# A change to a kernel

A Trainium2 kernel in raw Bass. Each change is traced through the code before it is run; then its result is given, and at the end why.

## The inputs

From the reference program:

~~~python
D_MODEL = 1024
BATCH = 1
SEQ = 256
DEPTH = 2
HEAD_DIM = 64
N_HEADS_A = 4
N_HEADS_B = 6
N_HEADS_C = 6
WIDTH_A = N_HEADS_A * HEAD_DIM
WIDTH_B = N_HEADS_B * HEAD_DIM
WIDTH_C = N_HEADS_C * HEAD_DIM
MIX_WIDTH = WIDTH_A + WIDTH_B + WIDTH_C
DIFF_DIM = HEAD_DIM // 2
ROPE_THETA = 500000.0
ROPE_FRACTION = 4
Q_BLOCK = 128
DILATED_CONFIGS = ((128, 1), (512, 4), (2048, 16))
SW_BLOCK = 64
GRID_W = 64
NA_ROWS_MAX = 8
NA_COLS = 16
D_FF_DENSE = 2816
N_EXPERTS = 8
TOP_K = 2
D_FF_EXPERT = 3584
N_DENSE = (DEPTH + 1) // 2
N_MOE = DEPTH // 2
DEEPNORM_ALPHA = (2 * DEPTH) ** 0.25
DEEPNORM_BETA = (8 * DEPTH) ** -0.25
LN_EPS = 1e-5
NEG = -1e30
kernel_name = 'hybrid_diff_dilated_natten_moe_encoder'
_drawn_inputs = setup_inputs
def setup_inputs(seed: int = 0) -> dict:
    key = jax.random.key(seed)
    ks = jax.random.split(key, 18)
    D = D_MODEL
    f32 = jnp.float32
    def nrm(k, shape, scale):
        return jax.random.normal(k, shape, f32) * scale
    col_scale = np.ones(3 * MIX_WIDTH, np.float32)
    off = 0
    for w in (WIDTH_A, WIDTH_B, WIDTH_C):
        col_scale[off + 2 * w: off + 3 * w] = DEEPNORM_BETA
        off += 3 * w
    return {
        'x': nrm(ks[0], (BATCH, SEQ, D), 1.0),
        'w_in': nrm(ks[1], (DEPTH, D, 3 * MIX_WIDTH), D ** -0.5) * jnp.asarray(col_scale),
        'w_out': nrm(ks[2], (DEPTH, MIX_WIDTH, D), MIX_WIDTH ** -0.5 * DEEPNORM_BETA),
        'beta_mix': 1.0 + nrm(ks[3], (DEPTH, MIX_WIDTH), 0.02),
        'diff_lambda': nrm(ks[4], (DEPTH, 4, DIFF_DIM), 0.1),
        'diff_norm_g': 1.0 + nrm(ks[5], (DEPTH, HEAD_DIM), 0.02),
        'na_rpb': nrm(ks[6], (DEPTH, N_HEADS_C, 2 * NA_ROWS_MAX - 1, 2 * NA_COLS - 1), 0.02),
        'ln1_g': 1.0 + nrm(ks[7], (DEPTH, D), 0.02),
        'ln1_b': nrm(ks[8], (DEPTH, D), 0.02),
        'ln2_g': 1.0 + nrm(ks[9], (DEPTH, D), 0.02),
        'ln2_b': nrm(ks[10], (DEPTH, D), 0.02),
        'ffn_w_gate': nrm(ks[11], (N_DENSE, D, D_FF_DENSE), D ** -0.5),
        'ffn_w_up': nrm(ks[12], (N_DENSE, D, D_FF_DENSE), D ** -0.5),
        'ffn_w_down': nrm(ks[13], (N_DENSE, D_FF_DENSE, D), D_FF_DENSE ** -0.5 * DEEPNORM_BETA),
        'moe_w_router': nrm(ks[14], (N_MOE, D, N_EXPERTS), D ** -0.5),
        'moe_w_gate': nrm(ks[15], (N_MOE, N_EXPERTS, D, D_FF_EXPERT), D ** -0.5),
        'moe_w_up': nrm(ks[16], (N_MOE, N_EXPERTS, D, D_FF_EXPERT), D ** -0.5),
        'moe_w_down': nrm(ks[17], (N_MOE, N_EXPERTS, D_FF_EXPERT, D), D_FF_EXPERT ** -0.5 * DEEPNORM_BETA),
    }
def setup_inputs(seed=0):
    import zlib
    import numpy as np
    out = dict(_drawn_inputs(seed))
    spreads = {}
    factors = {'beta_mix': 7.239, 'diff_lambda': 3.895, 'diff_norm_g': 8.0, 'na_rpb': 64.0}
    for name, (base, spread) in spreads.items():
        noise = np.random.default_rng([zlib.crc32(name.encode()), seed]).standard_normal(out[name].shape)
        drawn = base * np.exp(spread * noise) if base else spread * noise
        out[name] = __import__('jax').numpy.asarray(drawn.astype(out[name].dtype))
    for name, factor in factors.items():
        out[name] = (out[name] * factor).astype(out[name].dtype)
    return out
~~~

## The kernel

This version passes the check below. Parts that the changes do not touch are left out, as marked.

~~~python
from contextlib import ExitStack
import math
import numpy as np
import concourse.bass as bass
from concourse import mybir
P = 128
D = 1024
SEQ = 256
NT = SEQ // P
KT = D // P
DEPTH = 2
HD = 64
# ... lines 13 to 15 left out
DIFF = HD // 2
GRID_W, NA_ROWS, NA_COLS = 64, 8, 16
ROWS = SEQ // GRID_W
F_DENSE, F_EXP, NE = 2816, 3584, 8
# ... lines 20 to 25 left out
CW = 512
# ... lines 27 to 38 left out
NR = 6
NRE = 7
RUN = 3
NH = 3
IDLE_BANK = 2
UNIT = 2048
IN_CHUNKS = QKV // CW
U_IN = 2 * IN_CHUNKS
U_OUT = D // 256
FFN_W = [CW] * (F_DENSE // CW) + [F_DENSE % CW]
U_FFN_COL = [2] * (F_DENSE // CW) + [1]
U_FFN = 2 * sum(U_FFN_COL) + F_DENSE // 256
BASE_IN = [0, U_IN + U_OUT + U_FFN]
BASE_OUT = [b + U_IN for b in BASE_IN]
BASE_FFN = BASE_OUT[0] + U_OUT
BASE_MOE = BASE_OUT[1] + U_OUT
WIDE = 2 * CW
NCH = 1 + (F_EXP - CW) // WIDE
PARTS = [2] + [4] * (NCH - 1)
HALVES_OF = [1] + [2] * (NCH - 1)
COL_AT = [0] + [CW + c * WIDE for c in range(NCH - 1)]
TILE_AT = [a // P for a in COL_AT]
GROUPS_TO = [2 * sum(HALVES_OF[0:c]) for c in range(NCH + 1)]
# ... lines 62 to 68 stand in the diff
def interleaved(n_l, n_s):
    larges = [("L", i) + u for i in range(n_l) for u in expert_units()]
    smalls = [("S", i) + u for i in range(n_s) for u in expert_units()]
    if not larges:
        return smalls
    order, done, pause = [], 0, False
    for k, unit in enumerate(larges):
        order.append(unit)
        if unit[2:4] == ("down", N_DOWN - 2):
# ... lines 78 to 90 left out
TRIO, PAIR, REST = interleaved(2, 3), interleaved(1, 1), interleaved(0, 1)
U_TRIO, U_PAIR, U_REST = len(TRIO), len(PAIR), len(REST)
DUMMY = NE
AT_KEY, AT_LARGE, AT_TRIO, AT_PAIR, AT_REST = 24, 48, 49, 50, 51
# ... lines 95 to 104 left out
LARGE_AT = {name: [u for u, unit in enumerate(units) if unit[0] == "L"]
            for name, units in (("trio", TRIO), ("pair", PAIR), ("rest", REST))}
def load_order(units):
    large = [u for u, unit in enumerate(units) if unit[0] == "L"]
    free_at = {u: large[o - AHEAD] if o >= AHEAD else o - AHEAD for o, u in enumerate(large)}
    return sorted(range(len(units)), key=lambda u: (free_at.get(u, u), u))
LOADS = {name: load_order(units) for name, units in (("trio", TRIO), ("pair", PAIR), ("rest", REST))}
LOAD_OF = {name: [order.index(u) for u in range(len(order))] for name, order in LOADS.items()}
assert all([(units[u][0], units[u][2:]) for u in LOADS[name][0:FIRST_UNITS]]
           == [(units[0][0], v) for v in expert_units()[0:FIRST_UNITS]]
           for name, units in (("trio", TRIO), ("pair", PAIR), ("rest", REST)))
# ... lines 116 to 121 stand in the diff
for _name, _w in (("ident", P), ("iota", P), ("before", P), ("ones", P), ("lower", NE * NE),
                  ("bias_b", NT * SEQ), ("mask_c", GRID_W), ("cos_a", NT * 8), ("sin_a", NT * 4),
                  ("cos_b", NT * 16), ("sin_b", NT * 8), ("minus_half", NT)):
    TABLE[_name] = (_at, _w)
# ... lines 126 to 159 left out
def encoder(nc, x, w_in, w_out, beta_mix, diff_lambda, diff_norm_g, na_rpb, ln1_g, ln1_b, ln2_g, ln2_b,
            ffn_w_gate, ffn_w_up, ffn_w_down, moe_w_router, moe_w_gate, moe_w_up, moe_w_down, table, out):
    ctx = ExitStack()
    with ctx:
        def sb(name, shape, dt=F32, scope=None):
            return (scope or ctx).enter_context(nc.sbuf_tensor(name, shape, dt))
        def sem(name):
            return ctx.enter_context(nc.semaphore(name))
        raw = sb("raw", [P, NR, UNIT])
# ... lines 169 to 174 left out
        acc = sb("acc", [P, NT, D])
# ... lines 176 to 179 left out
        stats = sb("stats", [P, NT, 12])
        mean_var = sb("mean_var", [P, NT, 2])
        var_eps = sb("var_eps", [P, NT])
        rstd = sb("rstd", [P, NT])
# ... lines 184 to 213 left out
        with ExitStack() as s:
            raw_last = sb("raw_last", [P, UNIT], scope=s)
            hT_hi = sb("hT_hi", [P, F_EXP // P, SEQ], F32R, scope=s)
            hT_lo = sb("hT_lo", [P, F_EXP // P, SEQ], F32R, scope=s)
# ... lines 218 to 233 left out
            first = sb("first", [P, NT, NE], scope=s)
# ... lines 235 to 252 left out
        def const(name, *shape):
            o, w = TABLE[name]
            v = tab[:, o:o + w]
            if len(shape) == 2:
                v = v.rearrange("p (a b) -> p a b", b=shape[1])
            return v
# ... lines 259 to 263 left out
        raw_in = [sem(f"raw_in{i}") for i in range(NR)]
# ... lines 265 to 292 left out
        gb_last = sem("gb_last")
# ... lines 294 to 303 left out
        var_ready = sem("var_ready")
        rstd_ready = sem("rstd_ready")
# ... lines 306 to 345 left out
        g_in = sem("g_in")
        selT_psum = sem("selT_psum")
        selT_in = sem("selT_in")
        y_in = sem("y_in")
# ... lines 350 to 360 stand in the diff
            return raw[:, PIECE_SLOT:PIECE_SLOT + NE // 2, :].rearrange("p s n -> p (s n)")[:, bass.ds(e, PIECE)]
        def small_out(units):
            return 2 if units is REST else 6
        def large_before(units):
            return [sum(1 for unit in units[0:u] if unit[0] == "L") for u in range(len(units))]
        def scatter_units(units, i):
            end = units.index(("S", i, "down", N_DOWN - 1, 0))
            spots = [u for u in range(end + 1, len(units)) if units[u][0] == "L" and units[u][2:4] != ("down", N_DOWN - 2)]
            spots = [min(u, len(units) - 1) for u in (spots + [len(units)] * 2)[0:2]]
# ... lines 370 to 376 stand in the diff
            return kind != "down" and part == PARTS[c] - 1
        def hidden_group(kind, c, part):
            if kind == "gate" and c > 0:
                before, i = c - 1, part
            elif kind == "down":
# ... lines 382 to 391 left out
        def additions(units):
            adds = []
# ... lines 394 to 399 left out
        def added_at(units, who, i, q):
            return [a[1:] for a in additions(units)].index((who, i, q)) + 1
# ... lines 402 to 466 left out
        def _(sp):
            def load_tokens(tt):
                sp.dma_start(xtok[:, tt, :], x[0, tt * P:(tt + 1) * P, :]).then_inc(x_in[tt], 16)
            def load(n, src):
                if n >= NR:
                    sp.wait_ge(lo_done, n - NR + 1)
# ... lines 473 to 487 left out
            for l in range(DEPTH):
# ... lines 489 to 496 left out
                if l == 0:
                    cols = ffn_units(U_FFN_COL)
# ... lines 499 to 503 left out
            for e in range(NE):
                sp.wait_ge(lo_done, BASE_OUT[1] + e // 2 + 1)
                sp.dma_start(raw[:, PIECE_SLOT + e // 2, (e % 2) * PIECE:(e % 2 + 1) * PIECE].rearrange("p (k n) -> p k n", n=CW),
                             moe_w_gate[0, e, 0:PIECE // CW * P, 0:CW].rearrange("(k p) n -> p k n", p=P)).then_inc(pieces_in, 16)
# ... lines 508 to 550 left out
            sp.wait_ge(lo_done, BASE_MOE - NR + 1)
# ... lines 552 to 570 left out
            with sp.If(n_rest > 0):
                with sp.Fori(0, n_rest) as i:
                    expert_loads(REST, LOADS["rest"], 0, sp.snap(n_large + n_trio * 3 + n_pair + i),
                                 sp.snap(n_trio * U_TRIO + n_pair * U_PAIR + i * U_REST), 0, sp.snap(n_trio + n_pair + i))
            sp.wait_ge(unit_used, sp.snap(n_trio * U_TRIO + n_pair * U_PAIR + n_rest * U_REST + (BASE_MOE + LAST_LOAD_USED)))
# ... lines 576 to 591 stand in the diff
            nc.gpsimd.memset(half_a[:], -0.5).then_inc(half_set, 1)
            def lambda_table(l):
                pool.dma_start(lam_in[:], diff_lambda[l:l + 1].broadcast_to([P, 4, DIFF])).then_inc(small_in, 16)
            def small_tables():
                pool.dma_start(gain_a[:], diff_norm_g.unsqueeze(0).broadcast_to([P, DEPTH, HD])).then_inc(small_in, 16)
# ... lines 597 to 616 left out
            def inverse_roots(ln, split=None):
                for tt in range(NT):
                    if tt == 1 and split is not None:
                        pool.wait_ge(ln_done, ln * NT + 1)
                        pool.wait_ge(lo_done, split)
                        pool.wait_ge(hi_done, split + 1)
                        nc.gpsimd.tensor_tensor(w_lo[:, split % NH, :], raw[:, split % NR, :],
                                                w_hi[:, split % NH, :].bitcast(F32), ALU.subtract).then_inc(lo_done, 1)
                    n = ln * NT + tt + 1
                    pool.wait_ge(var_ready, n)
                    nc.gpsimd.tensor_tensor(rstd[:, tt:tt + 1], var_eps[:, tt:tt + 1],
                                            const("minus_half")[:, 0:1], ALU.pow).then_inc(rstd_ready, 1)
            def norm_rows(ln, g, b, l):
                if ln:
# ... lines 631 to 645 stand in the diff
                padded_rows(l)
                lambda_table(l)
                if l == 0:
                    small_tables()
# ... lines 650 to 652 left out
                pool.dma_start(row[:], beta_mix[l:l + 1, :].broadcast_to([P, D])).then_inc(beta_in, 16)
# ... lines 654 to 657 left out
                    pool.wait_ge(half_set, 1)
                for qt in range(NT):
                    pool.wait_ge(ms_ready, NT * l + qt + 1)
                    nc.gpsimd.tensor_tensor(rms_a[:], ms_a[:], half_a[:], ALU.pow).then_inc(rms_ready, 1)
# ... lines 662 to 669 stand in the diff
            def split_hi(n):
                act.wait_ge(raw_in[n % NR], 16 * (n // NR + 1))
                if n >= NH:
                    act.wait_ge(unit_used, n - NH + 1)
                nc.scalar.activation(w_hi[:, n % NH, :], raw[:, n % NR, :], ACT.Copy).then_inc(hi_done, 1)
            HALVES = (slice(0, UNIT // 2), slice(UNIT // 2, UNIT))
            def first_split_hi(n):
                act.wait_ge(first_in, 16)
                nc.scalar.activation(w_hi[:, n % NH, HALVES[0]], raw[:, n % NR, HALVES[0]], ACT.Copy).then_inc(first_hi, 1)
                act.wait_ge(raw_in[0], 16)
                nc.scalar.activation(w_hi[:, n % NH, HALVES[1]], raw[:, n % NR, HALVES[1]], ACT.Copy).then_inc(hi_done, 1)
# ... lines 681 to 683 left out
            def transposed(rnd, tt):
                for half in range(2):
                    g = 2 * tt + half
                    act.wait_ge(t_psum, 4 * rnd + g + 1)
                    nc.scalar.activation(xT_hi[:, 4 * half:4 * half + 4, tt * P:(tt + 1) * P],
                                         bank[:, TOKEN_BANKS[g], :].rearrange("p (k t) -> p k t", t=P), ACT.Copy).then_inc(t_hi, 1)
            def qk_group(l, k):
                act.wait_ge(qk_psum, 8 * l + k + 1)
                nc.scalar.activation(qk_part(qk_hi, k), qk_psum_part(k), ACT.Copy).then_inc(qk_hi_in, 1)
            def merged_group(l, m):
                act.wait_ge(m_psum, N_MERGED * l + m + 1)
                nc.scalar.activation(merged_part(qk_hi, m), merged_psum_part(m), ACT.Copy).then_inc(m_hi, 1)
            def proj_copy(l, u, tt):
# ... lines 697 to 701 left out
                nc.scalar.activation(proj[:, tt, j * CW:(j + 1) * CW], bank[:, 6 + tt, :],
                                     ACT.Copy).then_inc(proj_in, 1)
            def exps(l, a):
# ... lines 705 to 709 left out
                for i in range(2):
                    at = sum_column(kind, heads, i)
                    src = bank[:, 2 * (ga % 2) + i, 0:SEQ] if kind == "a" else score[:, ga % 2, i, :]
                    ins = nc.scalar.activation(prob[:, ga % 2, i, :], src, ACT.Exp,
                                               bias=neg_max[:, ga % 4, i:i + 1],
                                               scale=DIFF ** -0.5 if kind == "a" else 1.0,
                                               accum_out=sums[:, qt, at:at + 1])
                ins.then_inc(exp_done, 1)
            def prob_copy(l, a):
# ... lines 719 to 723 left out
                nc.scalar.activation(probT[:, ga % 2, 0:n, :], bank[:, 4, 0:n * P].rearrange("p (n q) -> p n q", q=P),
                                     ACT.Copy).then_inc(p_in, 1)
# ... lines 726 to 737 left out
            def gate_up(ub, w, w_col, cb, tts, split, off=0, off_c=0):
                cols = ffn_units(w_col)
# ... lines 740 to 811 left out
            act.wait_ge(unit_used, BASE_MOE - NH + 1)
            nc.scalar.activation(w_hi[:, BASE_MOE % NH, HALVES[0]], first_piece(act.snap(leader * PIECE)), ACT.Copy).then_inc(first_hi, 1)
# ... lines 814 to 820 left out
            def large_split(at, load, o, off, use):
                j, m = load[at[o]], BASE_MOE + o
                if o == 0 and at is LARGE_AT["trio"]:
                    act.wait_ge(block_in[0], 16)
                    nc.scalar.activation(w_hi[:, m % NH, HALVES[1]], block_buffer(0)[:, HALVES[1]], ACT.Copy).then_inc(hi_done, 1)
                    return
                act.wait_ge(block_in[j % NRE], 16 * (j // NRE + 1) + use)
                if o >= NH:
                    act.wait_ge(unit_used, BASE_MOE + at[o - NH] + 1 + off)
                elif at is LARGE_AT["trio"]:
                    act.wait_ge(unit_used, m - NH + 1)
                else:
                    act.wait_ge(unit_used, BASE_MOE + off)
                nc.scalar.activation(w_hi[:, m % NH, :], block_buffer(j), ACT.Copy).then_inc(hi_done, 1)
            def gathered_rows(item):
                act.wait_ge(rows_psum, item + 1)
                nc.scalar.activation(xg[:], bank[:, 5, 0:D // 4], ACT.Copy).then_inc(rows_in, 1)
            def gathered(item):
                act.wait_ge(gather_psum, item + 1)
                nc.scalar.activation(xs[:].rearrange("p (g a) j -> p a g j", a=2),
                                     bank[:, 5, D // 4:D // 2].rearrange("p (a g j) -> p a g j", a=2, j=SMALL),
                                     ACT.Copy).then_inc(g_in, 1)
            def small_half(c, kind, cs, used):
# ... lines 844 to 848 left out
                nc.scalar.activation(hid_s[P // 2:P, c % 2, :], bank[P // 2:P, 6 if kind == "gate" else 7, :],
                                     ACT.Copy).then_inc(s_half, 1)
# ... lines 851 to 854 left out
            def small_hidden(c, cs):
                act.wait_ge(s_psum, cs + (c + 1))
                n = HALVES_OF[c]
                nc.scalar.activation(hs[:, TILE_AT[c]:TILE_AT[c] + 4 * n, :].rearrange("p (h k) j -> p k h j", h=n),
                                     bank[:, 5, 0:4 * n * SMALL].rearrange("p (k h j) -> p k h j", h=n, j=SMALL),
                                     ACT.Copy).then_inc(s_in, 1)
# ... lines 861 to 870 left out
            def large_hidden_hi(c, tt, h, eb):
                act.wait_ge(e_psum, eb + (group_number(c, tt, h) + 1))
                nc.scalar.activation(hT_hi[hidden_part(c, tt, h)],
                                     bank[:, 4, :].rearrange("p (k t) -> p k t", t=P), ACT.Copy).then_inc(e_hi, 1)
            def small_outputs(units, used):
                act.wait_ge(unit_used, used)
                nc.scalar.activation(yo[:], bank[:, small_out(units), :], ACT.Copy).then_inc(y_in, 1)
            def run_units(units, at, load, off, use, large, small):
                fix = act.snap if units is not TRIO else int
# ... lines 880 to 923 left out
            with act.If(n_pair > 0):
                with act.Fori(0, n_pair) as r:
                    run_units(PAIR, LARGE_AT["pair"], LOAD_OF["pair"], act.snap(n_trio * U_TRIO + r * U_PAIR),
                              act.snap(n_trio * use_trio + r * use_pair), act.snap(n_trio * 2 + r), act.snap(n_trio * 3 + r))
            with act.If(n_rest > 0):
                with act.Fori(0, n_rest) as i:
# ... lines 930 to 938 stand in the diff
            def link(ins):
                steps[0] += 1
                ins.then_inc(dve_step, 1)
                dve.wait_ge(dve_step, steps[0])
            def split_lo(n, off=0):
                dve.wait_ge(hi_done, n + 1 + off)
                nc.vector.tensor_tensor(w_lo[:, n % NH, :], raw[:, n % NR, :], w_hi[:, n % NH, :].bitcast(F32),
                                        ALU.subtract).then_inc(lo_done, 1)
            HALVES = (slice(0, UNIT // 2), slice(UNIT // 2, UNIT))
# ... lines 948 to 957 left out
            def transposed(rnd, tt):
                for half in range(2):
# ... lines 960 to 962 left out
                    nc.vector.tensor_tensor(xT_lo[at], bank[:, TOKEN_BANKS[g], :].rearrange("p (k t) -> p k t", t=P),
                                            xT_hi[at].bitcast(F32), ALU.subtract).then_inc(t_lo, 1)
            def qk_group(l, k):
                dve.wait_ge(qk_hi_in, 8 * l + k + 1)
                nc.vector.tensor_tensor(qk_part(qk_lo, k), qk_psum_part(k), qk_part(qk_hi, k).bitcast(F32),
                                        ALU.subtract).then_inc(qk_lo_in, 1)
            def merged_group(l, m):
                dve.wait_ge(m_hi, N_MERGED * l + m + 1)
                nc.vector.tensor_tensor(merged_part(qk_lo, m), merged_psum_part(m), merged_part(qk_hi, m).bitcast(F32),
                                        ALU.subtract).then_inc(m_lo, 1)
            def masked_bias(l):
                dve.wait_ge(toeplitz_in, 32 * (l + 1))
                mask = const("mask_c").unsqueeze(1).broadcast_to([P, HC * 6, GRID_W])
                nc.vector.tensor_tensor(bias_c[:].rearrange("p h j c -> p (h j) c"), shifted[:, :, ::-1], mask,
                                        ALU.add).then_inc(bias_ready, 1)
            def rotary(c0, width, half, groups, name, rc, rs, chunk_count):
# ... lines 979 to 986 left out
                nc.vector.tensor_tensor(v[:, :, :, half:2 * half], rc[:, :, :, half:2 * half],
                                        rs[:, :, :, half:2 * half], ALU.add).then_inc(roped, 1)
            def split_router():
                nc.vector.tensor_copy(router_parts[:, :, 0:NE], router[:]).then_inc(wr_split, 1)
                dve.wait_ge(wr_split, 1)
                nc.vector.tensor_tensor(router_parts[:, :, NE:2 * NE], router[:], router_parts[:, :, 0:NE].bitcast(F32),
                                        ALU.subtract).then_inc(wr_split, 1)
            def lambda_terms(l):
                lam_init = 0.8 - 0.6 * math.exp(-0.3 * l)
                link(nc.vector.tensor_tensor(lam_prod[:], lam_in[:, 0:4:2, :], lam_in[:, 1:4:2, :], ALU.mult))
                nc.vector.tensor_reduce(lam_sum[:], lam_prod[:], AX.X, ALU.add).then_inc(lam_summed, 1)
# ... lines 998 to 1003 left out
            def row_max(l, a):
# ... lines 1005 to 1009 left out
                if kind == "a":
                    link(nc.vector.tensor_reduce(nm, s2, AX.X, ALU.max, negate=True))
                    nc.vector.tensor_scalar(nm, nm, DIFF ** -0.5, None, ALU.mult).then_inc(max_done, 1)
# ... lines 1013 to 1024 left out
            def mix_maps(l, a):
# ... lines 1026 to 1033 left out
                nc.vector.scalar_tensor_tensor(p0, p0, r[:, 0:1], p1, ALU.mult, ALU.add).then_inc(mixed, 1)
# ... lines 1035 to 1039 left out
            def squares(l, seg):
# ... lines 1041 to 1046 left out
                nc.vector.tensor_scalar(ms_a[:], ms_a[:], 1.0 / HD, EPS, ALU.mult, ALU.add).then_inc(ms_ready, 1)
            def merge_a(l, seg):
# ... lines 1049 to 1056 left out
                nc.vector.tensor_tensor(m, oa[:], rms_a[:].unsqueeze(2).broadcast_to([P, HA, HD]),
                                        ALU.mult).then_inc(merged, 1)
            def merge(l, seg):
# ... lines 1060 to 1065 left out
                nc.vector.tensor_tensor(m, o, r.unsqueeze(2).broadcast_to([P, n, HD]), ALU.mult).then_inc(o_read, 1)
                dve.wait_ge(o_read, l * NSEG + seg + 1)
                mf = proj[:, qt, c0:c0 + w]
                nc.vector.tensor_tensor(mf, mf, row[:, b0:b0 + w], ALU.mult).then_inc(merged, 1)
            def norm_sums(ln, tt, v, banks=None, unit=0, between=None):
                for h in range(2):
                    vh = v[:, h * CW:(h + 1) * CW]
                    if banks:
# ... lines 1074 to 1076 left out
                        else:
                            dve.wait_ge(unit_used, unit + 1)
# ... lines 1079 to 1085 left out
                nc.vector.tensor_scalar(var_eps[:, tt:tt + 1], mean_var[:, tt, 1:2], EPS, None,
                                        ALU.add).then_inc(var_ready, 1)
            def normalise_halves(ln, tt, v, gains, between=None):
                halves = (slice(0, CW), slice(CW, D))
# ... lines 1090 to 1094 left out
                dve.wait_ge(rstd_ready, ln * NT + tt + 1)
                for h, ready in zip(halves, (ln_half, ln_done)):
                    nc.vector.scalar_tensor_tensor(v[:, h], v[:, h], rstd[:, tt:tt + 1], gains[:, 1, h],
                                                   ALU.mult, ALU.add).then_inc(ready, 1)
# ... lines 1099 to 1119 left out
            def gate_up(ub, w, w_col, cb, tts, split, off=0, off_c=0):
                cols = ffn_units(w_col)
# ... lines 1122 to 1199 left out
            for tt in range(NT):
                for ch in range(2):
                    c = slice(ch * CW, (ch + 1) * CW)
                    nc.vector.tensor_scalar(acc[:, tt, c], xtok[:, tt, c], ALPHA, None,
                                            ALU.mult).then_inc(added, ADDED_0 // 4)
# ... lines 1205 to 1231 left out
            nc.vector.tensor_scalar(lead[:], counts[:, 0:1], float(2 * NE), None, ALU.add).then_inc(led, 1)
# ... lines 1233 to 1251 left out
            trio = work_f[:, AT_TRIO:AT_TRIO + 1]
# ... lines 1253 to 1260 left out
            nc.vector.tensor_tensor(top[:, 1, :], top[:, 1, :], top[:, 0, :], ALU.subtract).then_inc(diff_ready, 1)
            leader = dve.value_load(lead[0:1, 0:1], min_val=0, max_val=NE - 1)
            dve.wait_ge(first_hi, 2)
            nc.vector.tensor_tensor(w_lo[:, BASE_MOE % NH, HALVES[0]], first_piece(dve.snap(leader * PIECE)),
                                    w_hi[:, BASE_MOE % NH, HALVES[0]].bitcast(F32), ALU.subtract).then_inc(first_lo, 1)
# ... lines 1266 to 1276 left out
            def first_selection():
                steps[0] = steps_routed
                dve.wait_ge(diff_exped, 1)
                link(nc.vector.tensor_scalar(gate[:, 2, :], e_diff[:], 1.0, None, ALU.add))
                link(nc.vector.reciprocal(gate[:, 0, :], gate[:, 2, :]))
                link(nc.vector.tensor_tensor(gate[:, 1, :], gate[:, 0, :], e_diff[:], ALU.mult))
                nc.vector.tensor_tensor(first[:], first[:], gate[:, 0, :].unsqueeze(2).broadcast_to([P, NT, NE]), ALU.mult)
                link(nc.vector.tensor_tensor(second[:], second[:], gate[:, 1, :].unsqueeze(2).broadcast_to([P, NT, NE]), ALU.mult))
                link(nc.vector.tensor_tensor(comb[:, :, 0:NE], first[:], second[:], ALU.add))
                dve.wait_ge(pos_psum, 1)
                places = bank[:, 6, 0:NT * NE].rearrange("p (t e) -> p t e", e=NE)
                own_key = key[:, :, 0:NE]
                link(nc.vector.scalar_tensor_tensor(own_key, places, 1.0, chosen[:], ALU.add, ALU.mult))
                link(nc.vector.tensor_scalar(own_key, own_key, -1.0, None, ALU.add))
                select(0)
            def large_split(at, load, o, off, off_l):
                m = BASE_MOE + o
                if o == 0 and at is LARGE_AT["trio"]:
# ... lines 1295 to 1305 stand in the diff
            def small_gate(c, cs, item):
                if c > 1:
                    dve.wait_ge(s_psum, cs + (c - 1))
                dve.wait_ge(s_half, cs * 2 + (2 * c + 1))
                h = hid_s[:, c % 2, :]
                pair = nc.vector.tensor_tensor(h[0:P // 2], bank[0:P // 2, 6, :], h[P // 2:P], ALU.add)
# ... lines 1312 to 1316 left out
                nc.vector.tensor_tensor(h[0:SMALL], h[0:SMALL], h[SMALL:2 * SMALL], ALU.add).then_inc(s_gate, 1)
            def small_up(c, cs, item):
# ... lines 1319 to 1323 left out
                else:
                    pair.then_inc(s_up_pair, 1)
                    dve.wait_ge(s_up_pair, item + 1)
                    nc.vector.tensor_tensor(up_s[0:SMALL], up_s[0:SMALL], up_s[SMALL:2 * SMALL], ALU.add).then_inc(s_up, 1)
# ... lines 1328 to 1330 left out
                nc.vector.tensor_tensor(h[rows], h[rows], up_s[rows], ALU.mult).then_inc(s_hid, 1)
            def large_up(c, tt, gb, used):
# ... lines 1333 to 1339 left out
                nc.vector.tensor_tensor(h, h, bank[:, 2 * tt:2 * tt + n, :], ALU.mult).then_inc(e_hid, 1)
            def add_output(e, q, src):
                v = acc[:, q // 2, (q % 2) * CW:(q % 2 + 1) * CW]
                nc.vector.scalar_tensor_tensor(v, src, comb[:, q // 2, bass.ds(e, 1)], v, ALU.mult, ALU.add).then_inc(added, 1)
            def large_hidden_lo(c, tt, h, eb):
                dve.wait_ge(e_hi, eb + (group_number(c, tt, h) + 1))
                at = hidden_part(c, tt, h)
                nc.vector.tensor_tensor(hT_lo[at], bank[:, 4, :].rearrange("p (k t) -> p k t", t=P), hT_hi[at].bitcast(F32),
                                        ALU.subtract).then_inc(e_lo, 1)
# ... lines 1349 to 1357 left out
            def run_units(units, at, load, off, off_l, large, small, done):
                fix = dve.snap if units is not TRIO else int
                n_units = len(units)
                adds = [a for a in additions(units) if units is not TRIO or a[0:2] != (n_units - 1, "L")]
# ... lines 1362 to 1401 left out
            def last_additions(e):
                made = added_at(TRIO, "L", 1, 1) + ADDED_0
                dve.wait_ge(added, made)
                for q in (2, 3):
                    add_large(e, q, 1, BASE_MOE + U_TRIO)
            with dve.If(n_trio < 1):
                first_selection()
            with dve.If(n_trio > 0):
# ... lines 1410 to 1438 stand in the diff
            with dve.If(more < 1):
# ... lines 1440 to 1450 stand in the diff
                    last_additions(dve.value_load(work[0:1, 1:2], min_val=0, max_val=NE - 1))
                with dve.If(n_pair > 0):
                    with dve.Fori(0, n_pair) as r:
                        run_units(PAIR, LARGE_AT["pair"], LOAD_OF["pair"], dve.snap(n_trio * U_TRIO + r * U_PAIR),
                                  dve.snap(n_trio * L_TRIO + r * L_PAIR), dve.snap(n_trio * 2 + r),
                                  dve.snap(n_trio * 3 + r), dve.snap(n_trio * 20 + r * 8 + ADDED_0))
                with dve.If(n_rest > 0):
                    with dve.Fori(0, n_rest) as i:
# ... lines 1459 to 1466 stand in the diff
                nc.tensor.matmul(o, hi, wh, start=start, stop=False)
                nc.tensor.matmul(o, lo, wh, start=False, stop=False)
            def three(o, hi, lo, wh, wl, start, stop):
# ... lines 1470 to 1524 left out
            def row_units(n, group, last, xh, xl, tts, banks, off=0, tile_ready=None, next_tile=None,
                          after=0, last_by_half=False):
                for tt in tts[0:len(tts) - 1] if last_by_half else tts:
                    for g, i in enumerate(group):
                        if tile_ready:
                            tile_ready(tt, i * 4 // KT)
                        if tt == tts[0]:
                            pe.wait_ge(hi_done, n + g + 1 + off)
                        slot = (n + g) % NH
                        wh = w_hi[:, slot, :].rearrange("p (k n) -> p k n", k=4)
                        wl = w_lo[:, slot, :].rearrange("p (k n) -> p k n", k=4)
                        t = slice(tt * P, (tt + 1) * P)
                        for ch in range(2):
                            for k in range(2):
                                with_hi(bank[:, banks[2 * tt + ch], :], xh[:, 2 * i + k, t], xl[:, 2 * i + k, t],
                                        wh[:, 2 * k + ch, :], i == 0 and k == 0)
                        if tt == tts[0]:
                            pe.wait_ge(lo_done, n + g + 1 + off)
                        for ch in range(2):
                            for k in range(2):
                                ins = nc.tensor.matmul(bank[:, banks[2 * tt + ch], :], xh[:, 2 * i + k, t],
                                                       wl[:, 2 * k + ch, :], start=False, stop=i == last and k == 1)
                            if i == last and (tt, ch) != (tts[-1], 1):
                                ins.then_inc(bank_done, 1)
                        if tt == tts[-1]:
                            ins.then_inc(unit_used, 1)
                        if next_tile and g == after and tt != tts[-1]:
                            next_tile(tt + 1)
                if not last_by_half:
                    return
                t = slice(tts[-1] * P, (tts[-1] + 1) * P)
                for ch in range(2):
                    o = bank[:, banks[2 * tts[-1] + ch], :]
                    for g, i in enumerate(group):
                        wh = w_hi[:, (n + g) % NH, :].rearrange("p (k n) -> p k n", k=4)
                        wl = w_lo[:, (n + g) % NH, :].rearrange("p (k n) -> p k n", k=4)
                        for k in range(2):
                            with_hi(o, xh[:, 2 * i + k, t], xl[:, 2 * i + k, t], wh[:, 2 * k + ch, :], False)
                        for k in range(2):
                            ins = nc.tensor.matmul(o, xh[:, 2 * i + k, t], wl[:, 2 * k + ch, :], start=False,
                                                   stop=i == last and k == 1)
                        if ch == 1:
                            ins.then_inc(unit_used, 1)
                        elif i == last:
                            ins.then_inc(bank_done, 1)
# ... lines 1570 to 1645 left out
            def out_half(l, i, tt, middle=None):
# ... lines 1647 to 1746 left out
            for l in range(DEPTH):
                tile_ready, next_tile, after = operand(
# ... lines 1749 to 1813 left out
            tile_ready, next_tile, _ = making
# ... lines 1815 to 1897 left out
            def large_columns(m, c, part, off_l, bank_free, ends, middle):
# ... lines 1899 to 1901 left out
                for tt in range(NT):
# ... lines 1903 to 1905 left out
                    if tt == 0:
                        pe.wait_ge(hi_done, m + 1 + off_l)
# ... lines 1908 to 1911 left out
                    if tt == 0:
                        pe.wait_ge(lo_done, m + 1 + off_l)
# ... lines 1914 to 1947 left out
            def scatter(q):
                tt, ch = q // 2, q % 2
                half = slice(ch * 2 * SMALL, (ch + 1) * 2 * SMALL)
                nc.tensor.matmul(bank[:, SCATTER_BANKS[q], :], selT[half, tt, :], yo[half, :],
                                 start=True, stop=True).then_inc(scatter_psum, 1)
            def run_units(units, load, off, off_l, use, large, small, done):
                fix = pe.snap if units is not TRIO else int
                gathers = gathers_behind(units)
                ahead = large_before(units)
                made = {"small": 0, "sel": 0, "rows": 0, "gather": 0, "adds": 0}
                spots = [(spot, k, quarters) for k in range(3) if ("S", k, "gate", 0, 0) in units
                         for spot, quarters in scatter_units(units, k)]
                def bank5_read():
                    if made["small"]:
                        pe.wait_ge(s_in, fix(small * NCH + made["small"]))
                    if made["sel"]:
                        pe.wait_ge(selT_in, fix(small + made["sel"]))
                    if made["rows"]:
                        pe.wait_ge(rows_in, fix(small + made["rows"]))
                    if made["gather"]:
                        pe.wait_ge(g_in, fix(small + made["gather"]))
                    pe.wait_ge(added, done + made["adds"])
                def rows_behind(u):
                    if u in gathers:
                        bank5_read()
                        gather_rows(fix(small + gathers[u]))
                        made["rows"] += 1
                def gather_behind(u):
                    if u in gathers:
# ... lines 1977 to 1982 stand in the diff
                    m = BASE_MOE + ahead[u]
                    group = hidden_group(kind, c, part) if who == "L" else None
                    middle = None
                    if who == "L":
                        gb, eb = fix((large + i) * (2 * NCH)), fix((large + i) * GROUPS_TO[NCH])
# ... lines 1988 to 1991 left out
                    if who == "L" and kind == "gate":
                        def bank_free(tt):
                            if c > 0:
                                pe.wait_ge(e_hid, gb + (2 * (c - 1) + tt + 1))
                            else:
                                pe.wait_ge(added, done + (added_at(units, "L", i - 1, 2 * tt + 1) if i else 0))
# ... lines 1998 to 2001 left out
                    elif who == "L" and kind == "up":
                        def bank_free(tt):
                            pe.wait_ge(e_silu, gb + (2 * c + tt + 1))
                        large_columns(m, c, part, off_l, bank_free, last_part(kind, c, part), None)
                    elif who == "L" and c < N_DOWN - 2:
                        def bank_free(tt, half):
                            if c == 0:
                                pe.wait_ge(e_hid, gb + (2 * (NCH - 1) + tt + 1))
                        if c == 0:
# ... lines 2011 to 2021 stand in the diff
                        elif part == 0:
                            pe.wait_ge(s_gate, cs + c)
                        small_columns(load[u], c, part, 6, use)
                    elif who == "S" and kind == "up":
                        if part == 0 and c > 0:
                            pe.wait_ge(s_hid, cs + c)
                            bank5_read()
# ... lines 2029 to 2039 left out
                    if who == "S" and ((kind, part) == ("up", 0) and c > 0 or (kind, c) == ("down", 0)):
                        small_transposes(c - 1 if kind == "up" else NCH - 1)
                        made["small"] += 1
                    if (who, kind, c, part) == ("S", "up", 0, 1):
                        transpose_sel()
                        made["sel"] += 1
# ... lines 2046 to 2058 stand in the diff
                    run_units(TRIO, LOAD_OF["trio"], 0, 0, 0, 0, 0, ADDED_0)
            with pe.If(n_trio < 1):
                for tt in range(NT):
                    ins = nc.tensor.matmul(bank[:, 2 * tt, :], xT_hi[:, 0, tokens(tt)], first_h[:, 0, :], start=False, stop=True)
# ... lines 2063 to 2089 left out
~~~

## The check

Each version is built for the chip and then run in the instruction-level simulator with its race detector on. The run must end, and the outputs must be finite and agree with the reference within bounds. A version can fail by a data race, a semaphore race, a deadlock, NaN or inf, wrong values, a read of memory that it has not written, or a refusal by the build. The simulator fills memory that was never written with NaN and refuses most reads of bytes that still belong to an earlier tile. The race detector takes semaphore waits and drains, with what follows from them, as order. Queue order serves between TensorE's matmuls and transposes, except in the row-tile case below; on another engine it does not order a compute instruction's write after an earlier compute instruction's read, whatever the distance. It also counts as data races, when nothing orders them, two engines on one PSUM bank and 32-partition quadrant, reads included; two matmuls from different row tiles of one tiling mode into one bank and quadrant; and two Pool instructions in which different Q7 cores both read or both write the same 16 partitions, the cores being counted from each operand's start partition. A wait on an engine's compute instruction covers its earlier compute instructions. Most reads of SBUF or PSUM bytes last written under another tensor's name are refused, padding included.

## Change 1, to the kernel above

~~~diff
--- before.py
+++ after.py
@@ -62,7 +62,6 @@
 NF = F_EXP // P
 N_DOWN = F_EXP // 256
 GATHER_AT = 4
-SHIFT_AT = 3 * D // 4
 def expert_units():
     return ([(kind, c, part) for c in range(NCH) for kind in ("gate", "up") for part in range(PARTS[c])]
             + [("down", i, 0) for i in range(N_DOWN)])
@@ -116,6 +115,7 @@
 LAST_LOAD_USED = max(max(order[0:len(order) - NRE + 1]) + 1 - len(order) for order in LOADS.values())
 L_TRIO, L_PAIR = len(LARGE_AT["trio"]), len(LARGE_AT["pair"])
 assert all(u % NRE == 0 for u in (U_TRIO, U_PAIR, U_REST)) and L_TRIO % NH == 0 and L_PAIR % NH == 0 and F_DENSE % CW == 256
+assert [unit[0:4] for unit in TRIO[-3:]] == [("L", 1, "down", N_DOWN - 3 + g) for g in range(3)] and NH == 3
 assert F_EXP == COL_AT[-1] + WIDE and TILE_AT[-1] % 2 == 0
 TABLE = {}
 _at = 0
@@ -350,11 +350,8 @@
         scatter_psum = sem("scatter_psum")
         added = sem("added")
         dve_step = sem("dve_step")
+        out_half = sem("out_half")
         out_done = sem("out_done")
-        centred = sem("centred")
-        scaled = sem("scaled")
-        shifted_in = sem("shifted_in")
-        out_half = sem("out_half")
         def block_buffer(j):
             return raw[:, BLOCK_SLOTS[j % NRE], :] if BLOCK_SLOTS[j % NRE] < NR else raw_last[:]
         def first_piece(e):
@@ -370,7 +367,7 @@
             return [(spots[0], (0, 1, 2)), (spots[1], (3,))]
         SCATTER_BANKS = (6, 7, 5, 5)
         def gathers_behind(units):
-            first = {-1 if units is REST else 0: 0}
+            first = {-1 if units is REST else 1: 0}
             n_s = 1 + max(i for who, i, *_ in units if who == "S")
             return first | {units.index(("S", i, "down", GATHER_AT, 0)): i + 1 for i in range(n_s - 1)}
         def last_part(kind, c, part):
@@ -576,16 +573,11 @@
             last_rows = raw[:, BASE_MOE % NR, :].rearrange("p (r d) -> p r d", r=2)
             sp.dma_start(last_rows[:, 0, :], ln2_g[1:2, :].broadcast_to([P, D])).then_inc(gb_last, 16)
             sp.dma_start(last_rows[:, 1, :], ln2_b[1:2, :].broadcast_to([P, D])).then_inc(gb_last, 16)
-            def store(tt, cols):
-                sp.dma_start(out[0, tt * P:(tt + 1) * P, cols], acc[:, tt, cols]).then_inc(out_done, 16)
-            sp.wait_ge(shifted_in, 1)
-            store(0, slice(0, SHIFT_AT))
-            sp.wait_ge(out_half, 1)
-            store(1, slice(0, CW))
-            sp.wait_ge(shifted_in, 2)
-            store(0, slice(SHIFT_AT, D))
-            sp.wait_ge(out_half, 2)
-            store(1, slice(CW, D))
+            for tt in range(NT):
+                for h in range(2):
+                    cols = slice(h * CW, (h + 1) * CW)
+                    sp.wait_ge(out_half, 2 * tt + h + 1)
+                    sp.dma_start(out[0, tt * P:(tt + 1) * P, cols], acc[:, tt, cols]).then_inc(out_done, 16)
             sp.wait_ge(out_done, 16 * 2 * NT)
         @block.gpsimd
         def _(pool):
@@ -631,15 +623,6 @@
                     pool.wait_ge(ln_done, NT * ln)
                 pool.dma_start(acc[:, 0, :], g[l:l + 1, :].broadcast_to([P, D])).then_inc(gb_in, 16)
                 pool.dma_start(acc[:, 1, :], b[l:l + 1, :].broadcast_to([P, D])).then_inc(gb_in, 16)
-            def last_roots():
-                last_b = raw[:, BASE_MOE % NR, D:2 * D]
-                for tt, cols in enumerate((slice(0, SHIFT_AT), slice(SHIFT_AT, D))):
-                    pool.wait_ge(var_ready, (2 * DEPTH - 1) * NT + tt + 1)
-                    nc.gpsimd.tensor_tensor(rstd[:, tt:tt + 1], var_eps[:, tt:tt + 1],
-                                            const("minus_half")[:, 0:1], ALU.pow).then_inc(rstd_ready, 1)
-                    pool.wait_ge(gb_last, 32)
-                    pool.wait_ge(scaled, 1)
-                    nc.gpsimd.tensor_tensor(acc[:, 0, cols], acc[:, 0, cols], last_b[:, cols], ALU.add).then_inc(shifted_in, 1)
             for l in range(DEPTH):
                 if l:
                     pool.wait_ge(ln_done, NT * 2 * l)
@@ -662,8 +645,7 @@
                 inverse_roots(2 * l, BASE_OUT[l] + U_OUT - 2 + NH if l == 0 else None)
                 if l == 0:
                     norm_rows(2 * l + 1, ln2_g, ln2_b, l)
-                    inverse_roots(2 * l + 1, BASE_FFN + U_FFN - 2 + NH)
-            last_roots()
+                inverse_roots(2 * l + 1, BASE_FFN + U_FFN - 2 + NH if l == 0 else None)
         @block.scalar
         def _(act):
             act.dma_start(tab[:, 0:P], table[:, 0:P]).then_inc(ident_in, 16)
@@ -930,9 +912,6 @@
                     run_units(REST, LARGE_AT["rest"], LOAD_OF["rest"], act.snap(n_trio * U_TRIO + n_pair * U_PAIR + i * U_REST),
                               act.snap(n_trio * use_trio + n_pair * use_pair + i * use_rest),
                               0, act.snap(n_trio * 3 + n_pair + i))
-            act.wait_ge(centred, 1)
-            act.wait_ge(rstd_ready, (2 * DEPTH - 1) * NT + 1)
-            nc.scalar.activation(acc[:, 0, :], acc[:, 0, :], ACT.Copy, scale=rstd[:, 0:1]).then_inc(scaled, 1)
         @block.vector
         def _(dve):
             steps = [0]
@@ -1295,11 +1274,12 @@
                     dve.wait_ge(hi_done, m + 1)
                     nc.vector.tensor_tensor(w_lo[:, m % NH, HALVES[1]], block_buffer(0)[:, HALVES[1]],
                                             w_hi[:, m % NH, HALVES[1]].bitcast(F32), ALU.subtract).then_inc(lo_done, 1)
-                    first_selection()
                     return
                 dve.wait_ge(hi_done, m + 1 + off_l)
                 nc.vector.tensor_tensor(w_lo[:, m % NH, :], block_buffer(load[at[o]]),
                                         w_hi[:, m % NH, :].bitcast(F32), ALU.subtract).then_inc(lo_done, 1)
+                if o == 1 and at is LARGE_AT["trio"]:
+                    first_selection()
             def scatter_matrix(item):
                 dve.wait_ge(selT_psum, item + 1)
                 nc.vector.tensor_copy(selT, bank[:, 5, 0:NT * P].rearrange("p (t j) -> p t j", j=P)).then_inc(selT_in, 1)
@@ -1410,29 +1390,23 @@
                 with dve.Fori(0, n_trio) as r:
                     run_units(TRIO, LARGE_AT["trio"], LOAD_OF["trio"], 0, 0, 0, 0, ADDED_0)
             last_rows = raw[:, BASE_MOE % NR, :].rearrange("p (r d) -> p r d", r=2)
-            def final_sums(tt, half_added=None):
+            def final_norm(tt, half_added=None):
+                halves = (slice(0, CW), slice(CW, D))
                 for h in range(2):
                     if half_added:
                         half_added(h)
-                    ins = nc.vector.bn_stats(stats[:, tt, 6 * h:6 * h + 6], acc[:, tt, h * CW:(h + 1) * CW])
+                    ins = nc.vector.bn_stats(stats[:, tt, 6 * h:6 * h + 6], acc[:, tt, halves[h]])
                 link(ins)
                 link(nc.vector.bn_aggr(mean_var[:, tt, :], stats[:, tt, :]))
                 nc.vector.tensor_scalar(var_eps[:, tt:tt + 1], mean_var[:, tt, 1:2], EPS, None,
                                         ALU.add).then_inc(var_ready, 1)
-            def final_first():
-                final_sums(0)
                 dve.wait_ge(gb_last, 32)
-                nc.vector.scalar_tensor_tensor(acc[:, 0, :], acc[:, 0, :], mean_var[:, 0, 0:1], last_rows[:, 0, :],
-                                               ALU.subtract, ALU.mult).then_inc(centred, 1)
-            def final_second(half_added=None):
-                final_sums(1, half_added)
-                halves = (slice(0, CW), slice(CW, D))
                 for h in halves:
-                    link(nc.vector.scalar_tensor_tensor(acc[:, 1, h], acc[:, 1, h], mean_var[:, 1, 0:1], last_rows[:, 0, h],
+                    link(nc.vector.scalar_tensor_tensor(acc[:, tt, h], acc[:, tt, h], mean_var[:, tt, 0:1], last_rows[:, 0, h],
                                                         ALU.subtract, ALU.mult))
-                dve.wait_ge(rstd_ready, (2 * DEPTH - 1) * NT + 2)
+                dve.wait_ge(rstd_ready, (2 * DEPTH - 1) * NT + tt + 1)
                 for h in halves:
-                    nc.vector.scalar_tensor_tensor(acc[:, 1, h], acc[:, 1, h], rstd[:, 1:2], last_rows[:, 1, h],
+                    nc.vector.scalar_tensor_tensor(acc[:, tt, h], acc[:, tt, h], rstd[:, tt:tt + 1], last_rows[:, 1, h],
                                                    ALU.mult, ALU.add).then_inc(out_half, 1)
             steps_ahead = steps[0]
             more = dve.snap(n_pair + n_rest)
@@ -1440,11 +1414,11 @@
                 e = dve.value_load(work[0:1, 1:2], min_val=0, max_val=NE - 1)
                 made = added_at(TRIO, "L", 1, 1) + ADDED_0
                 dve.wait_ge(added, made)
-                final_first()
+                final_norm(0)
                 def half_added(h):
                     add_large(e, 2 + h, 1, BASE_MOE + U_TRIO)
                     dve.wait_ge(added, made + h + 1)
-                final_second(half_added)
+                final_norm(1, half_added)
             steps[0] = steps_ahead
             with dve.If(more > 0):
                 with dve.If(n_trio > 0):
@@ -1459,8 +1433,8 @@
                         run_units(REST, LARGE_AT["rest"], LOAD_OF["rest"], dve.snap(n_trio * U_TRIO + n_pair * U_PAIR + i * U_REST), 0, 0,
                                   dve.snap(n_trio * 3 + n_pair + i), dve.snap(n_trio * 20 + n_pair * 8 + i * 4 + ADDED_0))
                 dve.wait_ge(added, n_trio * 20 + n_pair * 8 + n_rest * 4 + ADDED_0)
-                final_first()
-                final_second()
+                for tt in range(NT):
+                    final_norm(tt)
         @block.tensor
         def _(pe):
             def with_hi(o, hi, lo, wh, start):
@@ -1977,6 +1951,14 @@
                         bank5_read()
                         gather(fix(small + gathers[u]))
                         made["gather"] += 1
+                def scatters_behind(u):
+                    for spot, k, quarters in spots:
+                        if spot == u:
+                            pe.wait_ge(y_in, fix(small + k + 1))
+                            bank5_read()
+                            for q in quarters:
+                                scatter(q)
+                            made["adds"] = added_at(units, "S", k, quarters[-1])
                 rows_behind(-1)
                 gather_behind(-1)
                 for u, (who, i, kind, c, part) in enumerate(units):
@@ -2011,11 +1993,14 @@
                             pe.wait_ge(e_lo, eb + GROUPS_TO[NCH - 1])
                         if 2 * c == TILE_AT[-1]:
                             pe.wait_ge(e_lo, eb + GROUPS_TO[NCH])
+                        if c == N_DOWN - 3 and units is TRIO and i == 1:
+                            row_units(m, [c, c + 1, c + 2], N_DOWN - 1, hT_hi, hT_lo, range(NT), range(2 * NT), off_l,
+                                      next_tile=lambda tt: scatters_behind(u), last_by_half=True)
+                            continue
                         row_units(m, [c], N_DOWN - 1, hT_hi, hT_lo, range(NT), range(2 * NT), off_l, bank_free,
                                   middle and (lambda tt: middle()))
-                    elif who == "L" and c == N_DOWN - 2:
-                        row_units(m, [c, c + 1], N_DOWN - 1, hT_hi, hT_lo, range(NT), range(2 * NT), off_l,
-                                  last_by_half=units is TRIO and i == 1)
+                    elif who == "L" and c == N_DOWN - 2 and not (units is TRIO and i == 1):
+                        row_units(m, [c, c + 1], N_DOWN - 1, hT_hi, hT_lo, range(NT), range(2 * NT), off_l)
                     elif who == "S" and kind == "gate":
                         if part == 0 and c == 0:
                             pe.wait_ge(g_in, item + 1)
@@ -2046,13 +2031,7 @@
                     rows_behind(u)
                     if u:
                         gather_behind(u - 1)
-                    for spot, k, quarters in spots:
-                        if spot == u:
-                            pe.wait_ge(y_in, fix(small + k + 1))
-                            bank5_read()
-                            for q in quarters:
-                                scatter(q)
-                            made["adds"] = added_at(units, "S", k, quarters[-1])
+                    scatters_behind(u)
             use_trio, use_pair, use_rest = (16 * u // NRE for u in (U_TRIO, U_PAIR, U_REST))
             with pe.If(n_trio > 0):
                 with pe.Fori(0, n_trio) as r:
~~~

### Trace

1. The hunks in order.
 - `SHIFT_AT` goes.
 - A new assert says TRIO ends in `("L", 1, "down", 11..13)` and `NH == 3`.
 - Semaphores `centred`, `scaled` and `shifted_in` go; `out_half` stays.
 - `gathers_behind` starts item 0 behind unit 1 instead of 0 (TRIO, PAIR).
 - SP stores four half rows under `out_half` 1 to 4.
 - Pool loses `last_roots` and runs `inverse_roots(3, None)`.
 - ACT loses its final scale.
 - DVE calls `first_selection` after trio split `o == 1`.
 - `final_norm(tt)` does the last norm on DVE, with the root from Pool.
 - PE gets `scatters_behind`, and one three-unit `row_units` call for the trio's last rows, with a `continue`.

2. Removed names. The waits on `centred`, `scaled` and `shifted_in` stood in SP, Pool and ACT, and each printed one leaves with its increment. `SHIFT_AT` was used in SP and Pool only, both removed. PE's local `def out_half` lies inside the tensor block; SP and DVE still see the semaphore.

3. Pool roots. For l=1, `inverse_roots(3)` waits `var_ready` at 3*2+0+1 = 7 and then 8, incrementing `rstd_ready` after each. DVE waits `(2 * DEPTH - 1) * NT + tt + 1` = 7, then 8. The counts agree. Is the old `rstd` column overwritten under a reader? DVE's readers for ln=2 precede its increment to 7, and the wait covers earlier DVE instructions. With `split=None` no `lo_done` increment is added. Both instructions start at partition 0, so no cores are mixed. `norm_rows` is still not called for ln=3, so `acc` is not overwritten by gains.

4. `final_norm` hazards on DVE, where the Trainium skill warns that a read after a write needs a semaphore. The second `bn_stats` is linked, covering the first; `bn_aggr` is linked; so `mean_var` and `stats` are ordered. `acc` halves are read by `bn_stats` and then written in place: the link orders that. Each centring instruction is linked before the second pass reads `acc`. `var_eps` has a column per tt and goes to Pool through `var_ready`. `last_rows` is waited for by `gb_last` 32 = two DMAs of 16. For tt=1, `half_added(h)` adds and waits `added` at made+h+1 before its `bn_stats`. `rstd[:, tt:tt + 1]` is a [P,1] operand, which is legal. All operands of `final_norm`'s own instructions are in SBUF from partition 0.

5. Stores. Increments come in the order (0,h0), (0,h1), (1,h0), (1,h1), values 1 to 4; SP waits `2 * tt + h + 1` = 1, 2, 3, 4, and the columns match `halves`. Later DVE work on row 1 touches other bytes than the stores in flight. `out_done` reaches 4*16 = 64 = `16 * 2 * NT`. Order and count hold.

6. `steps` across the two branches. `steps_ahead` is taken before the branch on `more`, and restored before the second one. Inside each, `link` counts up in issue order. There are more links than before, but nothing follows them. This bookkeeping is intact.

7. Could the moved selection deadlock? DVE now does lo(0), lo(1), selection. PE runs unit 0, then unit 1 (its second gate part), then `rows_behind(1)`, which needs the selection. Unit 1 needs only hi and lo of o=1, both before the selection. At u=2 `gather_behind(1)` issues the gather. With the old index 0, PE could wait on the selection between units 0 and 1; moving both by one keeps PE fed. `first_selection` reads bank 6 (`places`), and PE's first printed overwrite there is the small gate, which waits `g_in`, itself downstream of the selection.

8. Does the first small gate come late enough? It waits `g_in` at item+1, so in TRIO and PAIR it must stand at u=3 or later, since gather 0 is issued after unit 2. Lines 78 to 90 of `interleaved` are left out, so its place is not shown. ACT's order of `gathered_rows` and `gathered` is also left out. No printed line conflicts, and this remains a residual risk. REST keeps -1.

9. The merged down call. TRIO[-3] has c=11, so `c < N_DOWN - 2` (11 < 12) takes the branch. Group [11, 12, 13], last = 13. NCH = 4, TILE_AT = [0, 4, 12, 20], so the final `e_lo` wait fell at c=10 and all of `hT` is ready. `bank_free` only waits at c=0, so dropping it loses nothing. `start` is `i == 0 and k == 0`, false for all three, so the sums continue in banks 0 to 3.

10. Counts in that call. tt=0: `bank_done` +1 for ch 0 and +1 for ch 1 at i=13. Row 1 by half: ch 0 at i=13 gives +1, and ch 1 gives `unit_used` +1 for each of three units. The former [11] and [12, 13] calls gave the same 3 and 3. Units 12 and 13 then match no arm: the c == 12 arm excludes TRIO i=1, and c=13 has none. Nothing is doubled.

11. Weight slots. Three units take three different slots modulo 3. `hi_done` for o needs `unit_used` of o-3, namely rows 8, 9, 10, all issued before the group. So holding unit 11's `unit_used` to the end does not starve the splits of 12 and 13. Could SP's block loads be starved? Unit 13's load may wait on the load seven before it. With 84 large and 126 small units, about 1.5 small per large, the loads of 11 and 13 may lie close to `NRE` = 7 apart. `expert_loads` and the interleaving are left out, so this is an estimate.

12. Scatter inside the group. `next_tile` fires at g=0, tt=0, and `scatters_behind(u)` runs with the current u. It waits `y_in`, whose `small_outputs` needs only the small expert's end, an earlier unit. `bank5_read` waits adds already scattered. Neither needs units 11 to 13 to finish, and lo(11) has passed. Writes go to banks 6, 7, 5 while the open sums hold 0 to 3, so no `first_mm` clears a bank of theirs. A spot on the last unit is served by the tail call, where q=3 in bank 5 waits q=2's add through `made["adds"]`; that also separates the two row halves. The `continue` skips `rows_behind(u)` and `gather_behind(u - 1)`; u is a large unit, and only small down-4 units are keys.

13. DVE's place for these adds and for lo(12), lo(13) is left out. With adds first, the scatter is issued before PE needs lo(12); with splits first, they depend only on ACT. Both orders advance on what is printed.

14. Weighing. No fault follows from the printed lines. The riskiest new accesses are the scatters amid open accumulation, closed by `SCATTER_BANKS = (6, 7, 5, 5)` against banks 0 to 3 and by the `y_in` wait. A hang through unseen unit positions (steps 8 and 11) is what remains. The version is expected to pass.

Verdict before the run: it passes the check (chance of passing: 77 in 100).

### Result

The version passed the check. It also gave the right result on a Trainium2 chip.

## Why change 1 passed

A near version deadlocked:

~~~text
DeadlockException: Deadlock detected!
simulate(): machine quiescent with 7 timeline(s) still parked — deadlock:
  The program has branches, so an instruction said to be still to come may never run.
  Core 0: DVE is stuck at I-15169 (FusedRegOps, just before kernel.py:1323): scatter_psum (Sem202) is 11 and must be >= 12. PE I-14394 (Matmult, kernel.py:1925) would have added 1, but PE has gone past it and it hasn't run.
  Core 0: SP is stuck at I-2262 (DMACopy, kernel.py:580): out_half (Sem205) is 0 and must be >= 1. DVE I-5821 (TensorScalarPtr, kernel.py:1409) would add 1, but comes 25 instructions after I-15169, where DVE is stuck; 7 more instructions would add to it.
[cut]
~~~

From that version to this one:

~~~diff
--- before.py
+++ after.py
@@ -1952,4 +1952,12 @@
                         gather(fix(small + gathers[u]))
                         made["gather"] += 1
+                def scatters_behind(u):
+                    for spot, k, quarters in spots:
+                        if spot == u:
+                            pe.wait_ge(y_in, fix(small + k + 1))
+                            bank5_read()
+                            for q in quarters:
+                                scatter(q)
+                            made["adds"] = added_at(units, "S", k, quarters[-1])
                 rows_behind(-1)
                 gather_behind(-1)
@@ -1988,5 +1996,5 @@
                         if c == N_DOWN - 3 and units is TRIO and i == 1:
                             row_units(m, [c, c + 1, c + 2], N_DOWN - 1, hT_hi, hT_lo, range(NT), range(2 * NT), off_l,
-                                      last_by_half=True)
+                                      next_tile=lambda tt: scatters_behind(u), last_by_half=True)
                             continue
                         row_units(m, [c], N_DOWN - 1, hT_hi, hT_lo, range(NT), range(2 * NT), off_l, bank_free,
@@ -2024,11 +2032,5 @@
                     if u:
                         gather_behind(u - 1)
-                    for spot, k, quarters in spots:
-                        if spot == u:
-                            pe.wait_ge(y_in, fix(small + k + 1))
-                            bank5_read()
-                            for q in quarters:
-                                scatter(q)
-                            made["adds"] = added_at(units, "S", k, quarters[-1])
+                    scatters_behind(u)
             use_trio, use_pair, use_rest = (16 * u // NRE for u in (U_TRIO, U_PAIR, U_REST))
             with pe.If(n_trio > 0):
~~~

The fragile place is the `continue` in the merged branch for `c == N_DOWN - 3`. It leaves the loop body before the tail, where scatters assigned to that unit were issued. `scatter_units` excludes only `N_DOWN - 2`, so unit 11 may be a spot.

In the near version the scatters stood only in that tail. DVE then waits for `scatter_psum` to be 12 and finds 11. Three small experts of four quarters make 12 scatters in TRIO, so exactly one is missing. That fits a skipped `(spots[1], (3,))` at unit 11: the interleaving is not printed, but the only call that the repair adds is `scatters_behind(u)` at that unit. DVE parks before `final_norm`, so `out_half` stays 0 and SP is parked as well. The PE instruction named in the message is not tied to a branch.

The version keeps the scatter through `next_tile=lambda tt: scatters_behind(u)`. `row_units` calls it at tt=0, g=0, after `lo_done` for unit 11, and `u` still names that unit. Its write goes to bank 5 while the open sums hold banks 0 to 3, so, as the Trainium skill states, `first_mm` clears no bits of theirs. Unit 13 matches no arm and reaches the tail call.

The deciding rule comes from the code, with the count from the message: each awaited increment needs an issued instruction.

The trace in hindsight. The forecast was right. Step 12 decided it: the scatters are issued inside the group, and the `continue` is examined. It did not say that the tail call, skipped by that `continue`, would have lost a scatter.

Step 12 is false in "only small down-4 units are keys": `gathers_behind` also has key 1 for TRIO (`1: 0`). That key lies far earlier, so nothing is lost.

The other printed numbers recount correctly. Step 7's unit 1 as a gate part, step 8, step 11's estimate (`AHEAD` is not printed) and step 13 rested on left-out lines. The pass settles that those positions do not hang in this run.

To carry over. When several units of an unrolled loop are merged into one call followed by `continue`, list every action in the skipped tail and check that each one keyed to that unit is issued elsewhere, counting its semaphore to the final wait.
